# A change to a kernel

A Trainium2 kernel in raw Bass for eight cores. Each change is traced through the code before it is run; then its result is given, and at the end why.

## The inputs

From the reference program:

~~~python
D_MODEL = 1024
BATCH = 1
SEQ = 4096
DEPTH = 1
GRID_W = 64
CTX_LEN = 256
D_MIX = D_MODEL
D_A = D_MIX // 2
D_B = D_MIX - D_A
CHUNK = 128
SGU_GROUPS = 4
SGU_CH = D_A // SGU_GROUPS
NA_HEAD_DIM = 64
NA_HEADS = D_B // NA_HEAD_DIM
WIN_R = 8
WIN_C = 16
D_IN = 3 * D_A + 4 * D_B
BRANCH_WIDTHS = (D_A, D_A, D_A, D_B, D_B, D_B, D_B)
SPLIT_POINTS = tuple(int(s) for s in np.cumsum(BRANCH_WIDTHS)[:-1])
KV_START = 3 * D_A + D_B
KV_END = 3 * D_A + 3 * D_B
EPS = 1e-6
NEG_INF = -1e30
kernel_name = "hybrid_sgu_natten_prefix_block"
_drawn_inputs = setup_inputs
def setup_inputs(seed: int = 0) -> dict:
    key = jax.random.key(seed)
    ks = jax.random.split(key, 16)
    f32 = jnp.float32
    nrm = lambda k, shape: jax.random.normal(k, shape, dtype=f32)
    return {
        "x": nrm(ks[0], (BATCH, SEQ, D_MODEL)),
        "c": nrm(ks[1], (BATCH, D_MODEL)),
        "ctx": nrm(ks[2], (BATCH, CTX_LEN, D_MODEL)),
        "c_ctx": nrm(ks[3], (D_MODEL,)),
        "w_ada": nrm(ks[4], (DEPTH, D_MODEL, 3 * D_MODEL)) * (0.5 * D_MODEL ** -0.5),
        "b_ada": nrm(ks[5], (DEPTH, 3 * D_MODEL)) * 0.02,
        "norm_g": 1.0 + 0.02 * nrm(ks[6], (DEPTH, D_MODEL)),
        "w_in": nrm(ks[7], (DEPTH, D_MODEL, D_IN)) * D_MODEL ** -0.5,
        "sgu_norm_g": 1.0 + 0.02 * nrm(ks[8], (DEPTH, D_A)),
        "w_spatial": nrm(ks[9], (DEPTH, SGU_GROUPS, CHUNK, CHUNK)) * CHUNK ** -0.5,
        "b_spatial": nrm(ks[10], (DEPTH, SGU_GROUPS, CHUNK)) * 0.02,
        "q_norm_g": 1.0 + 0.02 * nrm(ks[11], (DEPTH, NA_HEAD_DIM)),
        "k_norm_g": 1.0 + 0.02 * nrm(ks[12], (DEPTH, NA_HEAD_DIM)),
        "rpb": nrm(ks[13], (DEPTH, NA_HEADS, 2 * WIN_R - 1, 2 * WIN_C - 1)) * 0.02,
        "w_out": nrm(ks[14], (DEPTH, D_MIX, D_MODEL)) * D_MIX ** -0.5,
    }
def setup_inputs(seed=0):
    import zlib
    import numpy as np
    out = dict(_drawn_inputs(seed))
    spreads = {}
    factors = {'ctx': 5.773,
     'b_ada': 6.379,
     'norm_g': 8.0,
     'sgu_norm_g': 8.0,
     'b_spatial': 8.0,
     'q_norm_g': 8.0,
     'k_norm_g': 8.0,
     'rpb': 8.0}
    for name, (base, spread) in spreads.items():
        noise = np.random.default_rng([zlib.crc32(name.encode()), seed]).standard_normal(out[name].shape)
        drawn = base * np.exp(spread * noise) if base else spread * noise
        out[name] = __import__('jax').numpy.asarray(drawn.astype(out[name].dtype))
    for name, factor in factors.items():
        out[name] = (out[name] * factor).astype(out[name].dtype)
    return out
~~~

## The kernel

This version passes the check below. Parts that the changes do not touch are left out, as marked.

~~~python
from contextlib import ExitStack
import numpy as np
import concourse.bass as bass
from concourse import mybir
F32 = mybir.dt.float32
F32R = mybir.dt.float32r
ACT = mybir.ActivationFunctionType
ALU = mybir.AluOpType
AX = mybir.AxisListType
CORES = 8
P = 128
D = 1024
KT = D // P
SEQ, CTX = 4096, 256
DA = 512
GROUPS = 4
H, DH = 8, 64
GW = 64
ROWS = SEQ // GW // CORES
OWN = ROWS * GW
OT = OWN // P
WR, WC = 8, 16
RPR, RPC = 2 * WR - 1, 2 * WC - 1
SLOTS = 2 * ROWS
LT = SLOTS * GW // P
TILES = LT + CTX // P
GR, HC = 4, 32
NG = OWN // P
KR, KC = GR + WR - 1, HC + WC // 2
LAT = KR * KC
KEYS = LAT + CTX
CR = 3
CHUNKS = [(r * KC, min(CR, KR - r) * KC) for r in range(0, KR, CR)] + [(LAT, P), (LAT + P, P)]
LC = len(CHUNKS) - 2
TR = KR + GR - 1
TPAD = HC - WC // 2
TW = RPC + 2 * TPAD + 1
ITEMS = NG * H
EPS = 1e-6
MASKED = 1e30
HIGHEST = 3.0e38
FIRST = OT
LATE = FIRST - 1
RAW = 4
EARLY_SUMS = 2
LATE_WEIGHTS = 7
BRING = 4
NKV, NIN, NW = 2 * KT, 7 * KT, 9 * KT
C_NORM, C_SHIFT, C_SCALE, C_GATE, C_COND, C_GQ, C_GK, NCOL = (*(i * KT for i in range(5)), 6 * KT, 6 * KT + 1, 6 * KT + 2)
SLOT_OF = [GR + 2 * i for i in range(OT)] + [0, 2, GR + ROWS, GR + ROWS + 2]
B_COND = (2, 6)
B_X = ((4, 1), (0, 5), (2, 3), (4, 1))
B_RSTD = 4
B_TURN = (1, 2, 3)
FIRST_K, FIRST_V = (7, 5, 0, 1), (6, 2, 3)
COL_BANKS, TOK_BANKS = (0, 1, 2, 3), (4, 5, 6, 7)
B_SCORE = (2, 0)
B_PT, B_O = 4, (6, 7)
B_OUT = ((2, 3), (0, 1), (4, 5), (6, 7))
HALF = KT // 2
STEPS = [[(k, c) for c in range(4)] for k in range(HALF)] + [[(k, c) for k in range(HALF, KT)] for c in range(4)]
QUERY_TURNS = {0: (0, 1), 1: (2,), 3: (3,)}
POOL_SPLITS = range(NKV + 2 * KT, NKV + 3 * KT)
def k_bank(t):
    return FIRST_K[t] if t < FIRST else (7 if t % 2 else 5)
def v_bank(t):
    return FIRST_V[t] if t < LATE else (6 if t % 2 else 0)
def key_turns(t, job):
    late = [(LATE, "v"), (FIRST, "k"), (FIRST, "v"), (FIRST + 1, "k"), (FIRST + 1, "v")]
    return late.index((t, job)) if (t, job) in late else t - 1 if job == "k" else None
def turn_bank(t):
    return B_TURN[(t + 1) % 3]
def build_program(nc):
    def inp(name, shape):
        return nc.dram_tensor(name, shape, F32, kind="ExternalInput").ap()
# ... lines 76 to 85 left out
    rpb_d = inp("rpb_rows", [NG // 2, H * TR * TW])
    mask_d = inp("mask", [NG, P, LAT])
    y_d = nc.dram_tensor("y", [OWN, D], F32, kind="ExternalOutput").ap()
    v_d = nc.dram_tensor("v_rows", [SLOTS, GW, DA], F32, kind="Internal").ap()
    table_d = nc.dram_tensor("bias_tables", [NG, HC, H * TR, KC], F32, kind="Internal").ap()
    es = ExitStack()
    def sb(name, shape, dt=F32, stack=es):
        return stack.enter_context(nc.sbuf_tensor(name, shape, dt))
    def overlay(name, *stages):
        made, most = [], 0
        for stage in stages:
            with ExitStack() as here:
                made.append([sb(n, s, dt, here) for n, s, dt in stage])
            most = max(most, sum(int(np.prod(s[1:])) for _, s, _ in stage))
        sb(name, [P, most])
        return made
    def sem(name):
        return es.enter_context(nc.semaphore(name))
# ... lines 104 to 112 left out
    h_sumsq, h_meansq, h_rstd = (sb(n, [P, 2, H]) for n in ("h_sumsq", "h_meansq", "h_rstd"))
    v_sumsq, v_meansq, v_rstd = (sb(n, [P, OT, GROUPS]) for n in ("v_sumsq", "v_meansq", "v_rstd"))
    least, den, rden = sb("least", [P, 2]), sb("den", [P, 2, H]), sb("rden", [P, H])
    w_a = sb("w_a", [P, KT, 2, DA], F32R)
    raw = [sb(f"w_raw{i}", [P, DA]) for i in range(RAW)]
    act_hi, act_lo = sb("act_hi", [P, KT, OWN], F32R), sb("act_lo", [P, KT, OWN], F32R)
    v_ctx = sb("v_ctx", [P, CTX // P, DA])
# ... lines 120 to 130 left out
    (cond_latent, cond_context), (qkn0, qkn1, _, squares), at_scores = overlay(
        "at_scores", [("cond_latent", [P, D], F32), ("cond_context", [P, D], F32)],
        [("qkn0", [P, DA], F32), ("qkn1", [P, DA], F32), ("context_pad", [P, D], F32), ("squares", [P, DA], F32)],
        [("scores0", [P, KEYS], F32), ("scores1", [P, KEYS], F32)]
        + [(f"v_win{i}", [P, DA], F32) for i in (2, 3, 7)])
    cond, qkn, scores = (cond_latent, cond_context), (qkn0, qkn1), at_scores[:2]
    (normed_first, _, x_third, weighted0, normed_second, weighted1, x_fourth), streaming, spreading, gating, attending = overlay(
        "at_stream",
        [("normed_first", [P, D], F32), ("start_pad", [P, D], F32)]
# ... lines 140 to 142 left out
        + [("v_sb0", [P, DA], F32), ("v_sb1", [P, DA], F32)],
        [("spread_pad", [P, OT * DA], F32), ("gate_cond", [P, D], F32), ("gate_tanh", [P, D], F32),
         ("branch_pad", [P, 2 * OWN], F32), ("w_gate0", [P, D], F32), ("w_gate1", [P, D], F32)],
        [("v_gate", [P, OT, DA], F32), ("mixed", [P, GROUPS, OWN], F32), ("branch0", [P, OWN], F32),
         ("branch1", [P, OWN], F32)],
        [("bias0", [P, KEYS], F32), ("bias1", [P, KEYS], F32), ("v_win0", [P, DA], F32),
         ("bias_pad", [P, OT * DA - 2 * KEYS - DA], F32),
         ("p_T0", [P, len(CHUNKS), P], F32), ("p_T1", [P, len(CHUNKS), P], F32)]
        + [(f"v_win{i}", [P, DA], F32) for i in (4, 5, 6)]
        + [("bias2", [P, KEYS], F32), ("bias3", [P, KEYS], F32), ("v_win1", [P, DA], F32)])
    x_cols, hf0, hf1, s_hi0, s_hi1, s_lo0, s_lo1, v_sb0, v_sb1 = streaming
    weighted_context = (weighted0, weighted1)
    hf, s_hi, s_lo, v_sb = (hf0, hf1), (s_hi0, s_hi1), (s_lo0, s_lo1), (v_sb0, v_sb1)
    gate_cond, gate_tanh, w_gate = spreading[1], spreading[2], spreading[4:6]
    v_gate, mixed, branch = gating[0], gating[1], gating[2:4]
    bias0, bias1, v_win0, _, p_T0, p_T1, *v_win456, bias2, bias3, v_win1 = attending
    bias, p_T = (bias0, bias1, bias2, bias3), (p_T0, p_T1)
    v_win = ((v_win0, v_win1, *at_scores[2:4]), (*v_win456, at_scores[4]))
    (junk,), (ws_T, bs_bc, sgu_bc), (mask0, mask1, o_div) = overlay(
        "at_spatial", [("junk", [P, D], F32)],
        [("ws_T", [P, GROUPS, P], F32), ("bs_bc", [P, GROUPS, P], F32), ("sgu_bc", [P, DA], F32)],
        [("mask0", [P, LAT], F32), ("mask1", [P, LAT], F32), ("o_div", [P, DA], F32)])
    mask = (mask0, mask1)
    branch += [v_win[1][LC - 1], o_div]
    banks = es.enter_context(nc.psum_tensor("banks", [P, 8, DA], F32))
    bank_pairs = banks[:].rearrange("p b c -> p (b c)")
    cols_in, spatial_in = sem("cols_in"), sem("spatial_in")
# ... lines 170 to 174 left out
    v_out = [sem(f"v_out{i}") for i in range(2)]
    table_out = sem("table_out")
    vwin_in = [[sem(f"v_win_in{i}_{j}") for j in range(LC)] for i in range(2)]
    bias_in = [sem(f"bias_in{i}") for i in range(BRING)]
# ... lines 179 to 195 left out
    turned, turned_hi, turned_split = sem("qk_turned"), sem("qk_turned_hi"), sem("qk_turned_split")
    v_copied, q_copied = sem("v_copied"), sem("q_copied")
# ... lines 198 to 200 left out
    mix_done, mix_biased = sem("mix_done"), sem("mix_biased")
    ua_done, ua_gelued = sem("ua_done"), sem("ua_gelued")
    branch_used = sem("branch_used")
    ga_done, ga_tanhed, ga_silued, outa_made, outa_rounded = (
        sem("ga_done"), sem("ga_tanhed"), sem("ga_silued"), sem("outa_made"), sem("outa_rounded"))
    gate_tanhed, gate_cond_ready, gate_used, gate_summed, gate_spread, gate_made = (
        sem(n) for n in ("gate_tanhed", "gate_cond_ready", "gate_used", "gate_summed",
                         "gate_spread", "gate_made"))
    bias_cleared, bias_ready = sem("bias_cleared"), sem("bias_ready")
# ... lines 210 to 216 left out
    def w_slot(n):
        if n < NKV:
            return (w_b if n % 2 else w_a)[:, n // 2]
        return w_a[:, n % KT]
    def x_place(t):
        return {2: x_third, 3: x_fourth}.get(t, x_t[t % 2])
    def x_arrived(t):
        return (x_in[t], 16) if t < FIRST else (x_in[t % 2], 16 * (t // 2))
    def x_norm_count(t):
        return (x1_normed, 1) if t == 1 else (x_normed, max(t, 1))
    def taken(t, half):
        if t < 2:
            return x_taken_act, 2 * t + half + 1
        return (x_taken_dve, t - 1) if half else (x_taken_act, t + 3)
    def x_square_count(t):
        return t + 1 - (t >= 1) - (t >= 3)
    def normed_place(t):
        return (normed_first, normed_second, x_third, x_fourth)[t]
    def split_count(n):
        if n in POOL_SPLITS:
            return w_split_pool, n - POOL_SPLITS.start + 1
        return w_split, n + 1 - (len(POOL_SPLITS) if n >= POOL_SPLITS.stop else 0)
    def h_seq(t, half):
        return KT + 2 * (t - FIRST) + half
    def h_parts(t, half):
        ks = slice(4 * half, 4 * half + 4)
        return s_hi[t % 2][:, ks], s_lo[t % 2][:, ks]
    def three_products(bank, left, right, first, last):
        nc.tensor.matmul(bank, left[0], right[0], start=first, stop=False)
        nc.tensor.matmul(bank, left[0], right[1], start=False, stop=False)
        return nc.tensor.matmul(bank, left[1], right[0], start=False, stop=last)
    def sides(parity):
        return (slice(0, DH), slice(DH, P))[::1 - 2 * parity]
    def key_places(t, parity):
        rows, others = sides(parity)
        at = SLOT_OF[t] * GW if t < LT else SLOTS * GW + (t - LT) * P
        hi, lo = (k_T[side, parity:H:2, at:at + P] for side in (rows, others))
        return banks[rows, turn_bank(t)].rearrange("p (h c) -> p h c", h=H // 2), rows, hi, lo
    def query_piece(t, parity, row):
        rows, _ = sides(parity)
        groups, at = slice(t // 2 * 2, t // 2 * 2 + 2), (2 * (t % 2) + row) * HC
        src = banks[rows, TOK_BANKS[t]].rearrange("p (h r b c) -> p h r b c", h=H // 2, r=2, b=2)[:, :, row]
        return src, rows, *(q[rows, part, parity:H:2, groups, at:at + HC] for part in range(2))
    def group_tokens(ap, g):
        rg, half = divmod(g, 2)
        rows = ap[:, :, rg * GR * GW:(rg + 1) * GR * GW].rearrange("p a (r c) -> p a r c", c=GW)
        return rows[:, :, :, half * HC:(half + 1) * HC]
    with es, nc.Block() as block:
        @block.sync
        def _(sp):
            def load_x(t):
                if t >= FIRST + 2:
                    sp.wait_ge(x_squared, x_square_count(t - 2))
                elif t >= FIRST:
                    sp.wait_ge(*x_norm_count(t - FIRST))
                sp.dma_start(x_place(t)[:], x_d[t]).then_inc(x_arrived(t)[0], 16)
# ... lines 273 to 278 left out
            def load_mod(j):
                if j >= 3:
                    sp.wait_ge(mods_ready, 2 * (j - 2))
                    sp.wait_ge(context_weighted, 2 * (j - 2))
                sp.dma_start(w_mod[j % 3][:].rearrange("p s d -> p (s d)"), wmod_d[j]).then_inc(wmod_in[j % 3], 16)
            def load_w(n):
                if n >= RAW:
                    sp.wait_ge(*split_count(n - RAW))
                sp.dma_start(raw[n % RAW][:], w_d[n]).then_inc(raw_in[n % RAW], 16)
            def store_v(t):
                sp.wait_ge(v_copied, t + 1)
                rows = v_d[SLOT_OF[t]:SLOT_OF[t] + 2].rearrange("r c d -> (r c) d")
                sp.dma_start(rows, v_sb[t % 2][:]).then_inc(v_out[t % 2], 16)
            sp.dma_start(cols[:], cols_d).then_inc(cols_in, 16)
            for t in range(FIRST):
                load_x(t)
# ... lines 295 to 324 left out
            sp.dma_start(bs_bc[:].rearrange("p g c -> p (g c)"), bs_d.to_broadcast([P, GROUPS * P])
                         ).then_inc(spatial_in, 16)
            sp.dma_start(sgu_bc[:], sgu_d.to_broadcast([P, DA])).then_inc(spatial_in, 16)
            for n in range(NKV, NKV + KT):
                load_w(n)
            sp.wait_ge(v_done, TILES)
            sp.dma_start(gate_cond[:], cond_d.to_broadcast([P, D])).then_inc(gate_cond_in, 16)
            for b in range(2):
                sp.wait_ge(v_out[b], 16 * LT // 2)
            def load_gate(k):
                if k >= 2:
                    sp.wait_ge(gate_used, k - 1)
                sp.dma_start(w_gate[k % 2][:], wgate_d[k]).then_inc(wgate_in[k % 2], 16)
            load_gate(0)
            load_gate(1)
            gate_after = {NKV + KT + RAW: 2, NKV + KT + RAW + 1: 3, POOL_SPLITS[0]: 4, POOL_SPLITS[1]: 5,
                          POOL_SPLITS.stop + RAW: 6, POOL_SPLITS.stop + RAW + 1: 7}
            for n in range(NKV + KT, NIN):
                load_w(n)
                if n in gate_after:
                    load_gate(gate_after[n])
            def load_values(g, j):
                if g >= 2:
                    sp.wait_ge(summed_v, H * (g - 1))
                rg, half = divmod(g, 2)
                rows = slice(GR * rg + CR * j, GR * rg + min(CR * (j + 1), KR))
                first = half * TPAD
                sp.dma_start(v_win[g % 2][j][0:CHUNKS[j][1], :], v_d[rows, first:first + KC, :]
                             ).then_inc(vwin_in[g % 2][j], 16)
            def load_bias(t):
                if t >= BRING:
                    sp.wait_ge(added, t - BRING + 1)
                g, h = divmod(t, H)
                for qr in range(GR):
                    rows = table_d[g, :, h * TR + GR - 1 - qr:h * TR + GR - 1 - qr + KR, :]
                    sp.dma_start(bias[t % BRING][qr * HC:(qr + 1) * HC, 0:LAT], rows.rearrange("q r c -> q (r c)")
                                 ).then_inc(bias_in[t % BRING], 16)
            def load_mask(g):
                if g >= 2:
                    sp.wait_ge(bias_ready, H * (g - 1))
                sp.dma_start(mask[g % 2][:], mask_d[g]).then_inc(mask_in[g % 2], 16)
            sp.wait_ge(turned_split, TILES + OT)
            for parity in range(2):
                rows, others = sides(parity)
                src, dst = (q[side].rearrange("p part (h two) g n -> p (part h) two (g n)", two=2)[:, :, parity]
                            for side in (rows, others))
                sp.dma_start(dst.bitcast(F32), src.bitcast(F32)).then_inc(q_copied, 16)
            sp.wait_ge(table_out, 16 * NG)
            sp.wait_ge(mix_done, OT)
            sp.wait_ge(mix_biased, OT)
            sp.wait_ge(gate_spread, 1)
            load_mask(0)
            for t in range(BRING):
                load_bias(t)
                load_values(0, t)
                load_w(NIN + t)
            load_mask(1)
            for n in range(NIN + BRING, NIN + KT):
                load_w(n)
            for t in range(BRING, ITEMS):
                g, h = divmod(t, H)
                load_bias(t)
                if t == H + 1:
                    sp.wait_ge(outa_made, GROUPS)
                    sp.wait_ge(branch_used, 2 * GROUPS)
                    for j in range(LC):
                        load_values(1, j)
                if h >= LC and 1 <= g < NG - 1:
                    load_values(g + 1, h - LC)
                if h == 2 and 1 < g + 1 < NG:
                    load_mask(g + 1)
            sp.wait_ge(scored, ITEMS)
            for i in range(OT):
                sp.dma_start(x_res[i][:], x_d[i]).then_inc(xres_in, 16)
            for n in range(NIN + KT, NW):
                load_w(n)
            for r in range(2 * OT):
                i, half = divmod(r, 2)
# ... lines 403 to 408 left out
        def _(pool):
            nc.gpsimd.memset(ident[:], 0.0).then_inc(ident_cleared, 1)
            nc.gpsimd.memset(minus_half[:], -0.5).then_inc(half_ready, 1)
            pool.wait_ge(ident_cleared, 1)
            nc.gpsimd.affine_select(out=ident[:], in_=ident[:], compare_op=ALU.not_equal, fill=1.0, base=0,
                                    pattern=[[-1, P]], channel_multiplier=1).then_inc(ident_ready, 1)
            pool.wait_ge(half_ready, 1)
            def root_x(t):
                pool.wait_ge(x_meaned, t + 1)
                nc.gpsimd.tensor_tensor(x_rstd[:, t:t + 1], x_meansq[:, t:t + 1], minus_half[:, 0:1],
                                        ALU.pow).then_inc(x_rooted, 1)
            def root_heads(i):
                pool.wait_ge(meaned, i + 1)
                if i >= 2:
                    pool.wait_ge(qk_normed, i - 1)
                nc.gpsimd.tensor_tensor(h_rstd[:, i % 2], h_meansq[:, i % 2], minus_half[:, 0:H], ALU.pow).then_inc(rooted, 1)
            def weigh_context(j):
# ... lines 426 to 445 left out
            def split_w(n):
                pool.wait_ge(w_hi, n + 1)
                w = w_slot(n)
                nc.gpsimd.tensor_tensor(w[:, 1, :], raw[n % RAW][:], w[:, 0, :].bitcast(F32), ALU.subtract
                                        ).then_inc(w_split_pool, 1)
# ... lines 451 to 454 left out
            for t in range(OT):
                pool.wait_ge(va_meaned, t + 1)
                nc.gpsimd.tensor_tensor(v_rstd[:, t], v_meansq[:, t], minus_half[:, 0:GROUPS],
                                        ALU.pow).then_inc(va_rooted, 1)
            def mask_bias(t):
                g, b = t // H, t % BRING
                pool.wait_ge(bias_in[b], 16 * GR * (t // BRING + 1))
                pool.wait_ge(mask_in[g % 2], 16 * (g // 2 + 1))
                nc.gpsimd.tensor_tensor(bias[b][:, 0:LAT], mask[g % 2][:], bias[b][:, 0:LAT],
                                        ALU.subtract).then_inc(bias_ready, 1)
            pool.wait_ge(mix_done, OT)
            pool.wait_ge(gate_spread, 1)
            for b in range(BRING):
                nc.gpsimd.memset(bias[b][:, LAT:KEYS], 0.0).then_inc(bias_cleared, 1)
            for t in range(BRING):
                mask_bias(t)
            for c in range(GROUPS):
                pool.wait_ge(ga_silued, c + 1)
                pool.wait_ge(branch_used, GROUPS)
                nc.gpsimd.tensor_tensor(branch[c][:], branch[c][:], mixed[:, c, :], ALU.mult
                                        ).then_inc(outa_made, 1)
            for t in range(BRING, ITEMS):
                mask_bias(t)
        @block.tensor
        def _(pe):
# ... lines 480 to 592 left out
            def gate_free(c):
                if c == 0:
                    pe.wait_ge(v_copied, TILES - 1)
                else:
                    pe.wait_ge(turned_split, TILES)
            def turn_queries(step):
                for t in QUERY_TURNS.get(step, ()):
                    turn_heads(TILES + t, TOK_BANKS[t])
# ... lines 601 to 623 left out
            def u_free(c):
                pe.wait_ge(gb_silued, c + 1)
                if c < 2:
                    pe.wait_ge(gate_made, 1)
            block_of_products(NKV + 3 * KT, COL_BANKS, False, u_free, ua_done, mix)
            def score(t):
# ... lines 630 to 632 left out
                    pe.wait_ge(added, t - 1)
                else:
                    pe.wait_ge(ua_gelued, GROUPS)
                    pe.wait_ge(q_copied, 32)
                at = B_SCORE[t % 2] * DA + DA
                latent = k_T[:, h, 0:SLOTS * GW].rearrange("p (r c) -> p r c", c=GW)[
                    :, GR * rg:GR * rg + KR, half * TPAD:half * TPAD + KC]
# ... lines 640 to 728 left out
        def _(act):
            def round_w(n):
                act.wait_ge(raw_in[n % RAW], 16 * (n // RAW + 1))
                if n >= NKV + KT:
                    before, k = divmod(n - NKV - KT, KT)
                    if k < KT - 1 or n >= NIN + KT:
                        act.wait_ge(w_used, (KT - 1) * before + k + 1)
                    else:
                        act.wait_ge((q_done, gb_done, va_done, ua_done, ga_done)[before], GROUPS)
                elif n >= NKV:
                    act.wait_ge(k_done, TILES)
                nc.scalar.activation(w_slot(n)[:, 0, :], raw[n % RAW][:], ACT.Copy).then_inc(w_hi, 1)
# ... lines 741 to 746 left out
            def norm_x(t):
                act.wait_ge(x_rooted, t + 1)
                nc.scalar.activation(normed_place(t)[:], x_place(t)[:], ACT.Copy, scale=x_rstd[:, t:t + 1]
                                     ).then_inc(x_normed, 1)
            def sum_context(j, s):
                act.wait_ge(context_weighted, 2 * j + s + 1)
                nc.scalar.activation(weighted_context[s][:], weighted_context[s][:], ACT.Copy, scale=0.5,
                                     accum_out=mods[:, 1, s, j:j + 1]).then_inc(context_mods, 1)
            def tanh_cond():
                act.wait_ge(cols_in, 16)
                nc.scalar.activation(cond_tanh[:], cols[:, C_COND:C_COND + 2 * KT], ACT.Tanh, scale=0.5
                                     ).then_inc(cond_tanhed, 1)
            def take_cond():
                act.wait_ge(cond_spread, 1)
                nc.scalar.activation(cond_latent[:], bank_pairs[:, B_COND[0] * DA:B_COND[0] * DA + D], ACT.Copy
                                     ).then_inc(cond_ready, 1)
# ... lines 763 to 801 left out
            def copy_v(t):
                act.wait_ge(v_done, t + 1)
                if 2 <= t < LT:
                    act.wait_ge(v_out[t % 2], 16 * (t // 2))
                nc.scalar.activation(v_sb[t % 2][:] if t < LT else v_ctx[:, t - LT, :], banks[:, v_bank(t)],
                                     ACT.Copy).then_inc(v_copied, 1)
            def round_keys(t):
                act.wait_ge(turned, t + 1)
                for parity in range(2):
                    src, rows, hi, _ = key_places(t, parity)
                    nc.scalar.activation(hi, src, ACT.Identity, scale=cols[rows, C_GK:C_GK + 1]).then_inc(turned_hi, 1)
            def round_queries(t):
                act.wait_ge(turned, TILES + t + 1)
# ... lines 815 to 926 left out
            def exp_item(t):
                act.wait_ge(added, t + 1)
                g, h = divmod(t, H)
                if g >= 2 and h == 0:
                    act.wait_ge(divided, g - 1)
                nc.scalar.activation(scores[t % 2][:], scores[t % 2][:], ACT.Exp, scale=-1.0,
                                     bias=least[:, t % 2:t % 2 + 1], accum_out=den[:, g % 2, h:h + 1]
                                     ).then_inc(exped, 1)
            def copy_probs(t):
                act.wait_ge(p_turned, t + 1)
                if t < 2:
                    act.wait_ge(outa_made, t + 2)
                else:
                    act.wait_ge(summed_v, t - 1)
                rows = CHUNKS[0][1]
                nc.scalar.activation(p_T[t % 2][0:rows, 0:LC, :],
                                     banks[0:rows, B_PT].rearrange("p (j c) -> p j c", j=LC), ACT.Copy
                                     ).then_inc(p_copied_a, 1)
            def tanh_gate(c):
                act.wait_ge(ga_done, c + 1)
                act.wait_ge(branch_used, c + 1)
                nc.scalar.activation(branch[c][:], banks[:, TOK_BANKS[c]], ACT.Tanh, scale=0.5
                                     ).then_inc(ga_tanhed, 1)
            def round_outa(c):
                act.wait_ge(outa_made, c + 1)
                act.wait_ge(ga_done, GROUPS)
                nc.scalar.activation(act_hi[:, c, :], branch[c][:], ACT.Copy).then_inc(outa_rounded, 1)
            for k in range(HALF):
                round_w(n + k)
            for c in range(GROUPS):
                tanh_gate(c)
                if c < 2:
                    exp_item(c)
            copy_probs(0)
            exp_item(2)
            round_outa(0)
            copy_probs(1)
# ... lines 964 to 989 left out
        def _(dve):
            def split_w(n):
                dve.wait_ge(w_hi, n + 1)
                w = w_slot(n)
                nc.vector.tensor_tensor(w[:, 1, :], raw[n % RAW][:], w[:, 0, :].bitcast(F32), ALU.subtract
                                        ).then_inc(w_split, 1)
# ... lines 996 to 1002 left out
            def take_x(t):
                dve.wait_ge(x_turned, 2 * t + 2)
                nc.vector.tensor_copy(xn_T[:, 4:KT, t * P:(t + 1) * P],
                                      banks[:, B_X[t][1]].rearrange("p (k c) -> p k c", k=4)).then_inc(x_taken_dve, 1)
# ... lines 1007 to 1221 left out
            def mean_values(t):
                dve.wait_ge(va_squared, t + 1)
                nc.vector.tensor_scalar(v_meansq[:, t], v_sumsq[:, t], 1.0 / P, EPS, ALU.mult, ALU.add
                                        ).then_inc(va_meaned, 1)
# ... lines 1226 to 1259 left out
            def add_bias(t):
                dve.wait_ge(scored, t + 1)
                dve.wait_ge(bias_ready, t + 1)
                if t == 0:
                    dve.wait_ge(bias_cleared, BRING)
                if t >= 2:
                    dve.wait_ge(p_turned, t - 1)
                at = B_SCORE[t % 2] * DA + DA - LAT
                nc.vector.tensor_tensor_reduce(
                    out=scores[t % 2][:], in0=bank_pairs[:, at:at + KEYS], in1=bias[t % BRING][:], scale=1.0,
                    scalar=HIGHEST, op0=ALU.add, op1=ALU.min, accum_out=least[:, t % 2:t % 2 + 1]
                ).then_inc(added, 1)
            def copy_probs(t):
                dve.wait_ge(p_turned, t + 1)
                if t < 2:
                    dve.wait_ge(outa_made, t + 2)
                else:
                    dve.wait_ge(summed_v, t - 1)
                nc.vector.tensor_copy(p_T[t % 2][:, LC:, :],
                                      banks[:, B_PT + 1, 0:CTX].rearrange("p (j c) -> p j c", j=2)
                                      ).then_inc(p_copied_d, 1)
            def silu_gate(c):
                dve.wait_ge(ga_tanhed, c + 1)
                nc.vector.scalar_tensor_tensor(out=branch[c][:], in0=branch[c][:], scalar=1.0,
                                               in1=banks[:, TOK_BANKS[c]], op0=ALU.add, op1=ALU.mult
                                               ).then_inc(ga_silued, 1)
            def split_outa(c):
                dve.wait_ge(outa_rounded, c + 1)
                nc.vector.tensor_tensor(act_lo[:, c, :], branch[c][:], act_hi[:, c, :].bitcast(F32), ALU.subtract
                                        ).then_inc(branch_used, 1)
            for k in range(HALF):
                split_w(n + k)
            for c in range(GROUPS - 1):
                silu_gate(c)
                if c < 2:
                    add_bias(c)
            for t in range(2, 3 + GROUPS):
                copy_probs(t - 2)
                add_bias(t)
                if t == 2:
                    silu_gate(GROUPS - 1)
                if t >= 3:
                    split_outa(t - 3)
            def divide(g):
                dve.wait_ge(summed_v, H * (g + 1))
                if g:
                    dve.wait_ge(divided, g)
                nc.vector.reciprocal(rden[:], den[:, g % 2, :]).then_inc(recip_ready, 1)
                dve.wait_ge(recip_ready, g + 1)
                if g:
                    dve.wait_ge(o_turned, g)
                nc.vector.scalar_tensor_tensor(
                    out=o_div[:].rearrange("p (h d) -> p h d", h=H),
                    in0=banks[:, B_O[g % 2]].rearrange("p (h d) -> p h d", h=H), scalar=0.5,
                    in1=rden[:].unsqueeze(2).to_broadcast([P, H, DH]), op0=ALU.mult, op1=ALU.mult
                ).then_inc(divided, 1)
            def gate_outputs(g):
                dve.wait_ge(o_turned, g + 1)
                out = group_tokens(sg_T[:], g)
                src = banks[:, B_O[g % 2]].rearrange("p (a r c) -> p a r c", a=GROUPS, r=GR)
                nc.vector.tensor_tensor(out, src, out, ALU.mult).then_inc(outb_made, 1)
            def split_outputs(g):
                dve.wait_ge(outb_rounded, g + 1)
                nc.vector.tensor_tensor(group_tokens(act_lo[:, 4:8], g), group_tokens(sg_T[:], g),
                                        group_tokens(act_hi[:, 4:8], g).bitcast(F32), ALU.subtract
                                        ).then_inc(outb_split, 1)
# ... lines 1326 to 1354 left out
def grid_row(core, slot):
    if core == 0 and slot == 0:
        return WR - 1
    return min(max(ROWS * core - GR + slot, 0), SEQ // GW - 1)
def window_masks(core):
    rows = SEQ // GW
    masks = np.full((NG, GR, HC, KR, KC), MASKED, np.float32)
    for g in range(NG):
        rg, half = divmod(g, 2)
        for qr in range(GR):
            r = ROWS * core + GR * rg + qr
            r0 = min(max(r - WR // 2, 0), rows - WR)
            for kr in range(KR):
                slot = GR * rg + kr
                row = ROWS * core - GR + slot
                if core == 0 and rg == 0 and kr == 0:
                    row = grid_row(core, slot)
                if not r0 <= row < r0 + WR:
                    continue
                for qc in range(HC):
                    c0 = min(max(half * HC + qc - WC // 2, 0), GW - WC)
                    first = c0 - half * TPAD
                    masks[g, qr, qc, kr, first:first + WC] = 0.0
    return masks.reshape(NG, P, LAT)
def kernel(x, c, ctx, c_ctx, w_ada, b_ada, norm_g, w_in, sgu_norm_g, w_spatial, b_spatial, q_norm_g, k_norm_g, rpb,
           w_out):
    from concourse import bacc
    from concourse.bass_utils import run_bass_kernel_spmd
    f = lambda a: np.asarray(a, np.float32)
    x2, ctx2 = f(x)[0].reshape(SEQ // GW, GW, D), f(ctx)[0].reshape(CTX // P, P, D)
    column = lambda v: f(v).reshape(-1, P).T
    cond = f(c).reshape(1, D)
    b = f(b_ada)[0]
    both = lambda v: np.tile(f(v)[0], 2)[:, None]
    cols = np.concatenate([column(f(norm_g)[0]), column(b[:D]), column(b[D:2 * D]), column(b[2 * D:]),
                           column(cond), column(c_ctx),
                           both(q_norm_g), both(k_norm_g)], axis=1)
    channels = f(w_ada)[0].T.reshape(3, KT, P, D)
    w_mod, w_gate = channels[0:2].transpose(1, 2, 0, 3).reshape(KT, P, 2 * D), channels[2]
    blocks = f(w_in)[0].reshape(KT, P, 7, DA).transpose(2, 0, 1, 3)
    u_a, v_a, g_a, q_b, k_b, v_b, g_b = blocks
    out = f(w_out)[0].reshape(2, KT // 2, P, 2, DA).transpose(0, 3, 1, 2, 4).reshape(2 * KT, P, DA)
    weights = np.concatenate([np.stack([k_b, v_b], axis=1).reshape(2 * KT, P, DA), q_b, g_b, v_a, u_a, g_a, out])
    shared = {
        "cols": cols, "cond": cond, "w_mod": w_mod, "w_gate": w_gate, "weights": weights,
        "w_spatial_t": f(w_spatial)[0].transpose(2, 0, 1).reshape(P, GROUPS * P),
        "b_spatial": f(b_spatial)[0].reshape(1, GROUPS * P), "sgu_norm_g": f(sgu_norm_g),
    }
    padded = np.zeros((H, RPR, TW), np.float32)
    padded[:, :, TPAD:TPAD + RPC] = f(rpb)[0]
    in_maps = []
    for core in range(CORES):
        slots = [SLOT_OF[t] + r for t in range(LT) for r in range(2)]
        tiles = x2[[grid_row(core, s) for s in slots]].reshape(LT, P, D)
        rows = np.concatenate([tiles, ctx2])
        table_rows = [list(range(TR)) for _ in range(NG // 2)]
        if core == 0:
            table_rows[0][:GR] = range(RPR - GR, RPR)
        in_maps.append({
            **shared, "x_rows": rows, "x_columns": rows[FIRST:].reshape(-1, P, KT, P).transpose(0, 3, 2, 1), "mask": window_masks(core),
            "rpb_rows": np.stack([padded[:, picked] for picked in table_rows]).reshape(NG // 2, H * TR * TW)})
    in_maps = [{name: np.ascontiguousarray(a) for name, a in m.items()} for m in in_maps]
    nc = bacc.Bacc("TRN2", target_bir_lowering=False, num_devices=CORES)
    build_program(nc)
    res = run_bass_kernel_spmd(nc, in_maps, core_ids=list(range(CORES)))
    return np.concatenate([res.results[core]["y"] for core in range(CORES)]).reshape(1, SEQ, D)
~~~

## The check

Each version is built for the chip and then run in the instruction-level simulator with its race detector on. The run must end, and the outputs must be finite and agree with the reference within bounds. A version can fail by a data race, a semaphore race, a deadlock, NaN or inf, wrong values, a read of memory that it has not written, or a refusal by the build. The simulator fills memory that was never written with NaN and refuses most reads of bytes that still belong to an earlier tile.

## Change 1, to the kernel above

~~~diff
--- before.py
+++ after.py
@@ -45,6 +45,7 @@
 EARLY_SUMS = 2
 LATE_WEIGHTS = 7
 BRING = 4
+V_STORES = 4
 NKV, NIN, NW = 2 * KT, 7 * KT, 9 * KT
 C_NORM, C_SHIFT, C_SCALE, C_GATE, C_COND, C_GQ, C_GK, NCOL = (*(i * KT for i in range(5)), 6 * KT, 6 * KT + 1, 6 * KT + 2)
 SLOT_OF = [GR + 2 * i for i in range(OT)] + [0, 2, GR + ROWS, GR + ROWS + 2]
@@ -86,7 +87,7 @@
     rpb_d = inp("rpb_rows", [NG // 2, H * TR * TW])
     mask_d = inp("mask", [NG, P, LAT])
     y_d = nc.dram_tensor("y", [OWN, D], F32, kind="ExternalOutput").ap()
-    v_d = nc.dram_tensor("v_rows", [SLOTS, GW, DA], F32, kind="Internal").ap()
+    v_d = nc.dram_tensor("v_rows", [2, SLOTS, KC, DA], F32, kind="Internal").ap()
     table_d = nc.dram_tensor("bias_tables", [NG, HC, H * TR, KC], F32, kind="Internal").ap()
     es = ExitStack()
     def sb(name, shape, dt=F32, stack=es):
@@ -113,6 +114,7 @@
     h_sumsq, h_meansq, h_rstd = (sb(n, [P, 2, H]) for n in ("h_sumsq", "h_meansq", "h_rstd"))
     v_sumsq, v_meansq, v_rstd = (sb(n, [P, OT, GROUPS]) for n in ("v_sumsq", "v_meansq", "v_rstd"))
     least, den, rden = sb("least", [P, 2]), sb("den", [P, 2, H]), sb("rden", [P, H])
+    bias, mask = [sb(f"bias{i}", [P, KEYS]) for i in range(BRING)], [sb(f"mask{i}", [P, LAT]) for i in range(2)]
     w_a = sb("w_a", [P, KT, 2, DA], F32R)
     raw = [sb(f"w_raw{i}", [P, DA]) for i in range(RAW)]
     act_hi, act_lo = sb("act_hi", [P, KT, OWN], F32R), sb("act_lo", [P, KT, OWN], F32R)
@@ -131,9 +133,8 @@
     (cond_latent, cond_context), (qkn0, qkn1, _, squares), at_scores = overlay(
         "at_scores", [("cond_latent", [P, D], F32), ("cond_context", [P, D], F32)],
         [("qkn0", [P, DA], F32), ("qkn1", [P, DA], F32), ("context_pad", [P, D], F32), ("squares", [P, DA], F32)],
-        [("scores0", [P, KEYS], F32), ("scores1", [P, KEYS], F32)]
-        + [(f"v_win{i}", [P, DA], F32) for i in (2, 3, 7)])
-    cond, qkn, scores = (cond_latent, cond_context), (qkn0, qkn1), at_scores[:2]
+        [("scores0", [P, KEYS], F32), ("scores1", [P, KEYS], F32)])
+    cond, qkn, scores = (cond_latent, cond_context), (qkn0, qkn1), at_scores
     (normed_first, _, x_third, weighted0, normed_second, weighted1, x_fourth), streaming, spreading, gating, attending = overlay(
         "at_stream",
         [("normed_first", [P, D], F32), ("start_pad", [P, D], F32)]
@@ -143,27 +144,21 @@
         + [("v_sb0", [P, DA], F32), ("v_sb1", [P, DA], F32)],
         [("spread_pad", [P, OT * DA], F32), ("gate_cond", [P, D], F32), ("gate_tanh", [P, D], F32),
          ("branch_pad", [P, 2 * OWN], F32), ("w_gate0", [P, D], F32), ("w_gate1", [P, D], F32)],
-        [("v_gate", [P, OT, DA], F32), ("mixed", [P, GROUPS, OWN], F32), ("branch0", [P, OWN], F32),
-         ("branch1", [P, OWN], F32)],
-        [("bias0", [P, KEYS], F32), ("bias1", [P, KEYS], F32), ("v_win0", [P, DA], F32),
-         ("bias_pad", [P, OT * DA - 2 * KEYS - DA], F32),
-         ("p_T0", [P, len(CHUNKS), P], F32), ("p_T1", [P, len(CHUNKS), P], F32)]
-        + [(f"v_win{i}", [P, DA], F32) for i in (4, 5, 6)]
-        + [("bias2", [P, KEYS], F32), ("bias3", [P, KEYS], F32), ("v_win1", [P, DA], F32)])
+        [("v_gate", [P, OT, DA], F32), ("mixed", [P, GROUPS, OWN], F32)]
+        + [(f"branch{c}", [P, OWN], F32) for c in range(GROUPS)],
+        [(f"v_win{i}", [P, DA], F32) for i in range(LC)]
+        + [("p_T0", [P, len(CHUNKS), P], F32), ("p_T1", [P, len(CHUNKS), P], F32)]
+        + [(f"v_win{LC + i}", [P, DA], F32) for i in range(LC)])
     x_cols, hf0, hf1, s_hi0, s_hi1, s_lo0, s_lo1, v_sb0, v_sb1 = streaming
     weighted_context = (weighted0, weighted1)
     hf, s_hi, s_lo, v_sb = (hf0, hf1), (s_hi0, s_hi1), (s_lo0, s_lo1), (v_sb0, v_sb1)
     gate_cond, gate_tanh, w_gate = spreading[1], spreading[2], spreading[4:6]
-    v_gate, mixed, branch = gating[0], gating[1], gating[2:4]
-    bias0, bias1, v_win0, _, p_T0, p_T1, *v_win456, bias2, bias3, v_win1 = attending
-    bias, p_T = (bias0, bias1, bias2, bias3), (p_T0, p_T1)
-    v_win = ((v_win0, v_win1, *at_scores[2:4]), (*v_win456, at_scores[4]))
-    (junk,), (ws_T, bs_bc, sgu_bc), (mask0, mask1, o_div) = overlay(
+    v_gate, mixed, branch = gating[0], gating[1], gating[2:]
+    p_T, v_win = attending[LC:LC + 2], (attending[:LC], attending[LC + 2:])
+    (junk,), (ws_T, bs_bc, sgu_bc), (o_div,) = overlay(
         "at_spatial", [("junk", [P, D], F32)],
         [("ws_T", [P, GROUPS, P], F32), ("bs_bc", [P, GROUPS, P], F32), ("sgu_bc", [P, DA], F32)],
-        [("mask0", [P, LAT], F32), ("mask1", [P, LAT], F32), ("o_div", [P, DA], F32)])
-    mask = (mask0, mask1)
-    branch += [v_win[1][LC - 1], o_div]
+        [("o_div", [P, DA], F32)])
     banks = es.enter_context(nc.psum_tensor("banks", [P, 8, DA], F32))
     bank_pairs = banks[:].rearrange("p b c -> p (b c)")
     cols_in, spatial_in = sem("cols_in"), sem("spatial_in")
@@ -254,9 +249,9 @@
         return banks[rows, turn_bank(t)].rearrange("p (h c) -> p h c", h=H // 2), rows, hi, lo
     def query_piece(t, parity, row):
         rows, _ = sides(parity)
-        groups, at = slice(t // 2 * 2, t // 2 * 2 + 2), (2 * (t % 2) + row) * HC
+        groups, at = slice(t // 2 * 2, t // 2 * 2 + 2), slice(2 * (t % 2) + row, P, GR)
         src = banks[rows, TOK_BANKS[t]].rearrange("p (h r b c) -> p h r b c", h=H // 2, r=2, b=2)[:, :, row]
-        return src, rows, *(q[rows, part, parity:H:2, groups, at:at + HC] for part in range(2))
+        return src, rows, *(q[rows, part, parity:H:2, groups, at] for part in range(2))
     def group_tokens(ap, g):
         rg, half = divmod(g, 2)
         rows = ap[:, :, rg * GR * GW:(rg + 1) * GR * GW].rearrange("p a (r c) -> p a r c", c=GW)
@@ -287,8 +282,10 @@
                 sp.dma_start(raw[n % RAW][:], w_d[n]).then_inc(raw_in[n % RAW], 16)
             def store_v(t):
                 sp.wait_ge(v_copied, t + 1)
-                rows = v_d[SLOT_OF[t]:SLOT_OF[t] + 2].rearrange("r c d -> (r c) d")
-                sp.dma_start(rows, v_sb[t % 2][:]).then_inc(v_out[t % 2], 16)
+                for half in range(2):
+                    for r in range(2):
+                        at = r * GW + half * TPAD
+                        sp.dma_start(v_d[half, SLOT_OF[t] + r], v_sb[t % 2][at:at + KC, :]).then_inc(v_out[t % 2], 16)
             sp.dma_start(cols[:], cols_d).then_inc(cols_in, 16)
             for t in range(FIRST):
                 load_x(t)
@@ -330,73 +327,82 @@
             sp.wait_ge(v_done, TILES)
             sp.dma_start(gate_cond[:], cond_d.to_broadcast([P, D])).then_inc(gate_cond_in, 16)
             for b in range(2):
-                sp.wait_ge(v_out[b], 16 * LT // 2)
+                sp.wait_ge(v_out[b], V_STORES * 16 * LT // 2)
             def load_gate(k):
                 if k >= 2:
                     sp.wait_ge(gate_used, k - 1)
                 sp.dma_start(w_gate[k % 2][:], wgate_d[k]).then_inc(wgate_in[k % 2], 16)
-            load_gate(0)
-            load_gate(1)
-            gate_after = {NKV + KT + RAW: 2, NKV + KT + RAW + 1: 3, POOL_SPLITS[0]: 4, POOL_SPLITS[1]: 5,
-                          POOL_SPLITS.stop + RAW: 6, POOL_SPLITS.stop + RAW + 1: 7}
-            for n in range(NKV + KT, NIN):
-                load_w(n)
-                if n in gate_after:
-                    load_gate(gate_after[n])
+            def copy_queries(parity, part):
+                sp.wait_ge(turned_split, TILES + OT)
+                rows, others = sides(parity)
+                src, dst = (q[side, part].rearrange("p (h two) g n -> p h two (g n)", two=2)[:, :, parity]
+                            for side in (rows, others))
+                sp.dma_start(dst.bitcast(F32), src.bitcast(F32)).then_inc(q_copied, 16)
             def load_values(g, j):
-                if g >= 2:
+                if g == 0 and j == 0:
+                    sp.wait_ge(mix_done, OT)
+                elif g == 1 and j == 0:
+                    sp.wait_ge(outa_made, GROUPS)
+                    sp.wait_ge(branch_used, 2 * GROUPS)
+                elif g >= 2:
                     sp.wait_ge(summed_v, H * (g - 1))
                 rg, half = divmod(g, 2)
                 rows = slice(GR * rg + CR * j, GR * rg + min(CR * (j + 1), KR))
-                first = half * TPAD
-                sp.dma_start(v_win[g % 2][j][0:CHUNKS[j][1], :], v_d[rows, first:first + KC, :]
+                sp.dma_start(v_win[g % 2][j][0:CHUNKS[j][1], :], v_d[half, rows].rearrange("r c d -> (r c) d")
                              ).then_inc(vwin_in[g % 2][j], 16)
             def load_bias(t):
                 if t >= BRING:
                     sp.wait_ge(added, t - BRING + 1)
                 g, h = divmod(t, H)
-                for qr in range(GR):
-                    rows = table_d[g, :, h * TR + GR - 1 - qr:h * TR + GR - 1 - qr + KR, :]
-                    sp.dma_start(bias[t % BRING][qr * HC:(qr + 1) * HC, 0:LAT], rows.rearrange("q r c -> q (r c)")
-                                 ).then_inc(bias_in[t % BRING], 16)
+                rows = bass.AP(table_d.tensor, (g * HC * H * TR + h * TR + GR - 1) * KC,
+                               [[H * TR * KC, HC], [-KC, GR], [1, LAT]])
+                sp.dma_start(bias[t % BRING][:, 0:LAT], rows
+                             ).then_inc(bias_in[t % BRING], 16)
             def load_mask(g):
                 if g >= 2:
                     sp.wait_ge(bias_ready, H * (g - 1))
                 sp.dma_start(mask[g % 2][:], mask_d[g]).then_inc(mask_in[g % 2], 16)
-            sp.wait_ge(turned_split, TILES + OT)
-            for parity in range(2):
-                rows, others = sides(parity)
-                src, dst = (q[side].rearrange("p part (h two) g n -> p (part h) two (g n)", two=2)[:, :, parity]
-                            for side in (rows, others))
-                sp.dma_start(dst.bitcast(F32), src.bitcast(F32)).then_inc(q_copied, 16)
-            sp.wait_ge(table_out, 16 * NG)
-            sp.wait_ge(mix_done, OT)
-            sp.wait_ge(mix_biased, OT)
-            sp.wait_ge(gate_spread, 1)
-            load_mask(0)
-            for t in range(BRING):
-                load_bias(t)
-                load_values(0, t)
-                load_w(NIN + t)
-            load_mask(1)
-            for n in range(NIN + BRING, NIN + KT):
+            load_gate(0)
+            load_gate(1)
+            gate_after = {NKV + KT + RAW: 2, NKV + KT + RAW + 1: 3, POOL_SPLITS[0]: 4, POOL_SPLITS[1]: 5,
+                          POOL_SPLITS.stop + RAW: 6, POOL_SPLITS.stop + RAW + 1: 7}
+            first_u, first_ga = NKV + 3 * KT, NKV + 4 * KT
+            for n in range(NKV + KT, NIN):
+                load_w(n)
+                if n in gate_after:
+                    load_gate(gate_after[n])
+                if first_u - RAW <= n < first_u:
+                    copy_queries(*divmod(n - first_u + RAW, 2))
+                if n == first_u:
+                    sp.wait_ge(table_out, 16 * NG)
+                    load_mask(0)
+                    load_bias(0)
+                if first_u + 1 <= n < first_u + BRING:
+                    load_bias(n - first_u)
+                if n == first_u + BRING + 2:
+                    load_mask(1)
+                if n >= NIN - LC:
+                    load_values(0, n - NIN + LC)
+            for n in range(NIN, NIN + BRING):
                 load_w(n)
             for t in range(BRING, ITEMS):
                 g, h = divmod(t, H)
                 load_bias(t)
-                if t == H + 1:
-                    sp.wait_ge(outa_made, GROUPS)
-                    sp.wait_ge(branch_used, 2 * GROUPS)
+                if t >= BRING + 2 and t < BRING + 2 + HALF:
+                    load_w(NIN + HALF + t - BRING - 2)
+                if t == H - 1:
                     for j in range(LC):
                         load_values(1, j)
                 if h >= LC and 1 <= g < NG - 1:
                     load_values(g + 1, h - LC)
                 if h == 2 and 1 < g + 1 < NG:
                     load_mask(g + 1)
+                if 2 * H <= t < 2 * H + RAW:
+                    load_w(NIN + KT + t - 2 * H)
             sp.wait_ge(scored, ITEMS)
             for i in range(OT):
                 sp.dma_start(x_res[i][:], x_d[i]).then_inc(xres_in, 16)
-            for n in range(NIN + KT, NW):
+            for n in range(NIN + KT + RAW, NW):
                 load_w(n)
             for r in range(2 * OT):
                 i, half = divmod(r, 2)
@@ -413,6 +419,8 @@
             nc.gpsimd.affine_select(out=ident[:], in_=ident[:], compare_op=ALU.not_equal, fill=1.0, base=0,
                                     pattern=[[-1, P]], channel_multiplier=1).then_inc(ident_ready, 1)
             pool.wait_ge(half_ready, 1)
+            for b in range(BRING):
+                nc.gpsimd.memset(bias[b][:, LAT:KEYS], 0.0).then_inc(bias_cleared, 1)
             def root_x(t):
                 pool.wait_ge(x_meaned, t + 1)
                 nc.gpsimd.tensor_tensor(x_rstd[:, t:t + 1], x_meansq[:, t:t + 1], minus_half[:, 0:1],
@@ -462,10 +470,6 @@
                 pool.wait_ge(mask_in[g % 2], 16 * (g // 2 + 1))
                 nc.gpsimd.tensor_tensor(bias[b][:, 0:LAT], mask[g % 2][:], bias[b][:, 0:LAT],
                                         ALU.subtract).then_inc(bias_ready, 1)
-            pool.wait_ge(mix_done, OT)
-            pool.wait_ge(gate_spread, 1)
-            for b in range(BRING):
-                nc.gpsimd.memset(bias[b][:, LAT:KEYS], 0.0).then_inc(bias_cleared, 1)
             for t in range(BRING):
                 mask_bias(t)
             for c in range(GROUPS):
@@ -633,7 +637,7 @@
                     pe.wait_ge(added, t - 1)
                 else:
                     pe.wait_ge(ua_gelued, GROUPS)
-                    pe.wait_ge(q_copied, 32)
+                    pe.wait_ge(q_copied, 64)
                 at = B_SCORE[t % 2] * DA + DA
                 latent = k_T[:, h, 0:SLOTS * GW].rearrange("p (r c) -> p r c", c=GW)[
                     :, GR * rg:GR * rg + KR, half * TPAD:half * TPAD + KC]
@@ -802,7 +806,7 @@
             def copy_v(t):
                 act.wait_ge(v_done, t + 1)
                 if 2 <= t < LT:
-                    act.wait_ge(v_out[t % 2], 16 * (t // 2))
+                    act.wait_ge(v_out[t % 2], V_STORES * 16 * (t // 2))
                 nc.scalar.activation(v_sb[t % 2][:] if t < LT else v_ctx[:, t - LT, :], banks[:, v_bank(t)],
                                      ACT.Copy).then_inc(v_copied, 1)
             def round_keys(t):
@@ -954,9 +958,9 @@
             for k in range(HALF):
                 round_w(n + k)
             for c in range(GROUPS):
-                tanh_gate(c)
                 if c < 2:
                     exp_item(c)
+                tanh_gate(c)
             copy_probs(0)
             exp_item(2)
             round_outa(0)
@@ -1289,15 +1293,13 @@
                                         ).then_inc(branch_used, 1)
             for k in range(HALF):
                 split_w(n + k)
-            for c in range(GROUPS - 1):
-                silu_gate(c)
+            for c in range(GROUPS):
                 if c < 2:
                     add_bias(c)
+                silu_gate(c)
             for t in range(2, 3 + GROUPS):
                 copy_probs(t - 2)
                 add_bias(t)
-                if t == 2:
-                    silu_gate(GROUPS - 1)
                 if t >= 3:
                     split_outa(t - 3)
             def divide(g):
@@ -1316,7 +1318,7 @@
             def gate_outputs(g):
                 dve.wait_ge(o_turned, g + 1)
                 out = group_tokens(sg_T[:], g)
-                src = banks[:, B_O[g % 2]].rearrange("p (a r c) -> p a r c", a=GROUPS, r=GR)
+                src = banks[:, B_O[g % 2]].rearrange("p (a c r) -> p a r c", a=GROUPS, r=GR)
                 nc.vector.tensor_tensor(out, src, out, ALU.mult).then_inc(outb_made, 1)
             def split_outputs(g):
                 dve.wait_ge(outb_rounded, g + 1)
@@ -1358,7 +1360,7 @@
     return min(max(ROWS * core - GR + slot, 0), SEQ // GW - 1)
 def window_masks(core):
     rows = SEQ // GW
-    masks = np.full((NG, GR, HC, KR, KC), MASKED, np.float32)
+    masks = np.full((NG, HC, GR, KR, KC), MASKED, np.float32)
     for g in range(NG):
         rg, half = divmod(g, 2)
         for qr in range(GR):
@@ -1374,7 +1376,7 @@
                 for qc in range(HC):
                     c0 = min(max(half * HC + qc - WC // 2, 0), GW - WC)
                     first = c0 - half * TPAD
-                    masks[g, qr, qc, kr, first:first + WC] = 0.0
+                    masks[g, qc, qr, kr, first:first + WC] = 0.0
     return masks.reshape(NG, P, LAT)
 def kernel(x, c, ctx, c_ctx, w_ada, b_ada, norm_g, w_in, sgu_norm_g, w_spatial, b_spatial, q_norm_g, k_norm_g, rpb,
            w_out):
@@ -1414,7 +1416,7 @@
             **shared, "x_rows": rows, "x_columns": rows[FIRST:].reshape(-1, P, KT, P).transpose(0, 3, 2, 1), "mask": window_masks(core),
             "rpb_rows": np.stack([padded[:, picked] for picked in table_rows]).reshape(NG // 2, H * TR * TW)})
     in_maps = [{name: np.ascontiguousarray(a) for name, a in m.items()} for m in in_maps]
-    nc = bacc.Bacc("TRN2", target_bir_lowering=False, num_devices=CORES)
+    nc = bacc.Bacc("TRN2", target_bir_lowering=False, num_devices=CORES, dynamic_dma_scratch_size=1024)
     build_program(nc)
     res = run_bass_kernel_spmd(nc, in_maps, core_ids=list(range(CORES)))
     return np.concatenate([res.results[core]["y"] for core in range(CORES)]).reshape(1, SEQ, D)
~~~

### Trace

1. The diff in order.
 - `V_STORES = 4` is new. `v_d` becomes `[2, SLOTS, KC, DA]`.
 - `bias` (4 × [P, 696]) and `mask` (2 × [P, 440]) get SBUF of their own.
 - `at_scores` loses three windows. `gating` gets four `branch` tiles. `attending` becomes four windows, `p_T0`, `p_T1`, four windows. `at_spatial` keeps only `o_div`.
 - `query_piece` interleaves query rows with step `GR`.
 - `store_v` makes four DMAs per tile, and the `v_out` waits scale.
 - SP: `copy_queries` is four DMAs, `load_values` gets guards, `load_bias` is one DMA with a hand-made AP, and the loads are reordered.
 - Pool: the `bias_cleared` memsets move early, and waits on `mix_done` and `gate_spread` go.
 - PE waits for `q_copied` 64.
 - ACT and DVE put items 0 and 1 before each gate step.
 - `gate_outputs` and the masks follow the new query order. The DMA scratch is 1024.

2. Constants: `KR` = 11, `KC` = 40, `LAT` = 440, `KEYS` = 696, `LC` = 4, `NG` = 4, `ITEMS` = 32, `NKV` = 16, `NIN` = 56, `LT` = 8, `TILES` = 10.

3. Space. Own tiles add 4·696·4 + 2·440·4 = 14656 bytes per partition. `at_scores` goes from 2928 to 2560 floats, 1472 bytes less. `at_spatial` stays at 1536 floats. The printed `at_stream` stages hold 7168 (`spreading`), 6144 and 5632 floats, so `spreading` still exceeds the changed ones. Net growth is 13184 bytes. The scratch is cut to 1024 by a new keyword; the Trainium skill's page on SBUF gives 16 KiB per partition as the descriptor carveout, so about 15 KiB comes back if the keyword governs it. The whole total cannot be formed, and nothing printed shows an overflow.

4. Do value stores and waits agree? `store_v(t)` increments `v_out[t % 2]` four times by 16, so 64 per tile. `copy_v(2)` waits for 64 and `copy_v(6)` for 192, each the full sum of all earlier tiles of that parity, and the next store waits for `v_copied`. The last SP wait is 4·16·4 = 256, equal to four tiles × 64. Rows 0..39 or 24..63 of each 64 are stored, inside the 128 partitions. This closes.

5. Do the new overlays hit live bytes? `v_win[0]` is floats 0..2047, over `v_gate`; `load_values(0, 0)` waits for `mix_done` OT. `p_T0` is 2048..2815, over `mixed` 0 and half of 1; `copy_probs(0)` waits for `outa_made` 2. `p_T1` is 2816..3583, over `mixed` 1 and 2; it waits for 3. `v_win[1]` is 3584..5631, over `mixed` 3 and `branch` 0..2; `outa_made` 4 and `branch_used` 8 cover it. `branch` 2 and 3 (5120..6143) lie on `w_gate0`. `u_free` waits for `gate_made`, but the gate sums are left out, so that order stays unproved.

6. Is the new bias source right and legal? Its base is row `h*TR + 3` of group `g`; dims are 32 queries with step `H*TR*KC`, 4 rows with step -40, and 440 contiguous floats. For `qr` = 3 it starts at row `h*TR`, for `qr` = 0 at `h*TR + 3`, ending at row `h*TR + 13` of `TR` = 14. It stays in bounds and selects the same rows as the old slices. The destination partition is `qc*4 + qr`, which matches `masks[g, qc, qr]`, the step of `GR` in `query_piece` and the `(a c r)` read. A 2-D destination against a 3-D source also occurs in the passing `load_values`. The stepping dims are on the DRAM side, and SBUF is plain.

7. How much does that load now signal? The old loop ran `for qr in range(GR)`, so four DMAs each did `.then_inc(bias_in[t % BRING], 16)`, 64 per load. The new body has one `sp.dma_start(bias[t % BRING][:, 0:LAT], rows).then_inc(bias_in[t % BRING], 16)`, which is 16 per load.

8. Does the waiting side change with it? `mask_bias` reads `pool.wait_ge(bias_in[b], 16 * GR * (t // BRING + 1))`. Counting from the marker that leaves out lines 451 to 454, that line is 461. The Pool hunk starts at 462 with the `mask_in` wait, and no other hunk touches 461. `V_STORES` scaled the value waits, but no edit removes `GR` here. For t = 0 the wait is `bias_in[0]` ≥ 64.

9. Can later loads supply the missing 48? In the SP weight loop, `n == 40` issues `load_bias(0)` and n = 41..43 issue `load_bias(1)` to `load_bias(3)`. Each semaphore reaches 16. Slot 0 is next incremented by `load_bias(4)`, which first does `sp.wait_ge(added, 1)`. The only producer of `added` is `add_bias` on DVE, and `add_bias(0)` waits for `bias_ready` 1. That comes only from `mask_bias(0)`, which waits for 64. The cycle is: Pool waits for `bias_in[0]`, whose next increment sits behind SP's wait on `added`; DVE waits for `bias_ready`. The Trainium skill's DMA page says that a DMA's increment of 16 is the sum over its engines, so one DMA cannot give 64. Nothing else printed increments `bias_in`.

10. What else stands behind the stop? ACT's `exp_item(0)` waits for `added` 1 and now precedes `tanh_gate(0)`. DVE's `add_bias(0)` precedes `silu_gate(0)`. Pool cannot reach its `outa_made` loop. The output can never be stored.

11. Is there an earlier stop? `copy_queries(0, 0)` at n = 36 waits for `turned_split` 14, before weights 37 to 39 are loaded. Whether ACT rounds the queries before `round_w(37)` is in lines left out. If not, that is also a hang, so it would not alter the kind of failure. `load_w(60)` at t = 6 would need only the split of 56.

12. The other moved waits. The `bias_cleared` memsets write columns 440..695 of dedicated tiles, while the loads write 0..439, so they are disjoint. `q_copied` gets 4 × 16 = 64, matching PE's wait. `mask[0]` and `mask[1]` are dedicated, and `mask_in` still gets 16 per load. `o_div` is written only after `summed_v` 8, long after `ws_T` was needed by the mixing.

13. Weighing. The certain fault on every schedule is the count on `bias_in`: 16 arrive and 64 are needed, with the refill behind the same chain. The possible races, such as `branch` 2 on `w_gate0`, rest on unseen lines. The forecast is that the build completes and the run stops, with Pool at `mask_bias(0)`, SP at `load_bias(4)` at the latest, and DVE at or before `add_bias(0)`.

Verdict before the run: it deadlocks (chance of passing: 2 in 100).

### Result

The version deadlocked.

~~~text
DeadlockException: Deadlock detected!
simulate(): machine quiescent with 7 timeline(s) still parked — deadlock:
  Core 0: DVE waits for PL, PL waits for SP, SP waits for DVE.
  Core 0: DVE is stuck at I-4304 (EventSemaphore, just before kernel.py:1272): bias_ready (Sem209) is 0 and must be >= 1. PL I-570 (TensorTensor, kernel.py:471) would add 1, but comes 1 instruction after I-569, where PL is stuck; 31 more instructions would add to it.
  Core 0: PL is stuck at I-569 (EventSemaphore, just before kernel.py:471): bias_in0 (Sem127) is 16 and must be >= 64. SP I-302 (DMACopy, kernel.py:359) would add 16, but SP is stuck at it; 6 more instructions would add to it.
  Core 0: SP is stuck at I-302 (DMACopy, kernel.py:359): added (Sem211) is 0 and must be >= 1. DVE I-4686 (ISA, kernel.py:1272) would add 1, but comes 2 instructions after I-4304, where DVE is stuck; 31 more instructions would add to it.
  Core 0: ACT is stuck at I-3412 (Activation, kernel.py:936): added (Sem211) is 0 and must be >= 1. DVE I-4686 (ISA, kernel.py:1272) would add 1, but comes 2 instructions after I-4304, where DVE is stuck; 31 more instructions would add to it.
  Core 0: PE is stuck at I-1937 (EventSemaphore, just before kernel.py:661): exped (Sem212) is 0 and must be >= 1. ACT I-3412 (Activation, kernel.py:936) would add 1, but ACT is stuck at it; 31 more instructions would add to it.
~~~

## Trying a fix

Steps 7 to 9 found this fault. The message has Pool at I-569 with bias_in0 at 16 against 64, SP at I-302 in the refill waiting for added, and DVE at I-4304 waiting for bias_ready. One DMA per load gives 16, so the wait in mask_bias must drop its factor GR.

~~~diff
--- before.py
+++ after.py
@@ -467,5 +467,5 @@
             def mask_bias(t):
                 g, b = t // H, t % BRING
-                pool.wait_ge(bias_in[b], 16 * GR * (t // BRING + 1))
+                pool.wait_ge(bias_in[b], 16 * (t // BRING + 1))
                 pool.wait_ge(mask_in[g % 2], 16 * (g // 2 + 1))
                 nc.gpsimd.tensor_tensor(bias[b][:, 0:LAT], mask[g % 2][:], bias[b][:, 0:LAT],
~~~

Each load of a slot adds 16, and mask_bias(t) now waits for 16 times the loads of that slot so far, so bias_in0 at 16 releases Pool, then DVE, then SP. The space total is unchanged. The risk is a second fault behind the first: the moved weight loads, the early branch tiles over w_gate0, or the hand-made table read. The run already reached the attention items, which speaks against an earlier stop. Chance of passing: 77 in 100.

The patched version passed the check.

The run confirms the cure: with 16 awaited per load, the cycle is gone, and the build, race detector and output check pass; the patched version was not run on a chip. The patch gives up nothing of the change and adds no order. Keeping the wait at 64 by issuing four DMAs of 16 each would bring back the split loads. The second faults that the forecast weighed did not appear, though some of them turn on left-out lines.

## Why change 1 failed

The rule that decides the case is in the code: the increments that can land before a wait passes must reach the count that it awaits. Before the change, the `GR` DMAs per load matched the factor `GR` in `mask_bias`. Even all 8 loads of a slot now give only 128, against a last wait of 512. After the repair, the next load of a slot follows `added`, hence the previous mask step, so two loads of one slot never share the count in flight. These are real semaphore waits, so a chip would hang too (not run).

The trace in hindsight. Steps 7 to 9 decided it. Steps 7 and 8 hold, and so does the cycle of step 9, but its clause that one DMA cannot give 64 is too wide. By the Trainium skill's DMA page, a completion increment may be a larger multiple of 16. This load gives 16 because its `then_inc` asks for 16. The message confirms step 13's places: Pool at `mask_bias(0)`, SP at `load_bias(4)`, DVE at `add_bias(0)`.

Step 11's doubt about `copy_queries` rested on left-out lines; SP reached I-302, so no hang occurs there. Step 5's doubt about `branch` 2 and 3 over `w_gate0` and step 3's unformed space total also rested on left-out lines. The failing version built, which settles the space, and the patched version carries the same layout through the race detector, which settles the order in the simulator only.

To carry over. When several DMAs that each increment a semaphore are merged into one, or one is split into several, recount every wait on that semaphore, including those on other engines that the diff does not touch. Then check whether the next increment sits behind the stuck wait.
